# A change to a kernel

A Trainium2 kernel in raw Bass. Each change is traced through the code before it is run; then its result is given, and at the end why.

## The inputs

From the reference program:

~~~python
D_MODEL = 1024
BATCH = 1
SEQ = 256
DEPTH = 1
GRID_W = 64
CTX_LEN = 256
RET_HEADS = 4
RET_DK = 128
RET_DV = 128
RET_CHUNK = 128
WIN_HEADS = 8
WIN_KV_HEADS = 2
WIN_HEAD_DIM = 64
WINDOW = 128
WIN_BLOCK = 128
NA_HEADS = 8
NA_HEAD_DIM = 64
NA_ROWS_MAX = 8
NA_COLS = 16
N_EXPERTS = 16
EXPERT_HIDDEN = 1024
CAPACITY_FACTOR = 2
N_BRANCHES = 3
N_MOD = 6
ROPE_BASE = 10000.0
EPS = 1e-6
NEG_INF = -1e30
RET_QK = RET_HEADS * RET_DK
RET_V = RET_HEADS * RET_DV
WIN_Q = WIN_HEADS * WIN_HEAD_DIM
WIN_KV = WIN_KV_HEADS * WIN_HEAD_DIM
NA_W = NA_HEADS * NA_HEAD_DIM
IN_SPLITS = (('q_r', RET_QK), ('k_r', RET_QK), ('v_r', RET_V), ('g_r', RET_V),
             ('q_w', WIN_Q), ('k_w', WIN_KV), ('v_w', WIN_KV),
             ('q_n', NA_W), ('k_n', NA_W), ('v_n', NA_W),
             ('gates', N_BRANCHES * D_MODEL))
IN_COLS = 2 * RET_QK + 2 * RET_V + WIN_Q + 2 * WIN_KV + 3 * NA_W + N_BRANCHES * D_MODEL
KV_NAMES = ('k_r', 'v_r', 'k_w', 'v_w', 'k_n', 'v_n')
def setup_inputs(seed=0):
    out = dict(first_inputs(seed))
    for name, value in second_inputs(seed + 1).items():
        if name != "x":
            out[name + "_2"] = value
    return out
def setup_inputs(seed=0):
    import zlib
    import numpy as np
    out = dict(_drawn_inputs(seed))
    spreads = {}
    factors = {'b_mod': 3.349,
     'g_mix': 8.0,
     'g_ffn': 7.318,
     'ret_gn': 8.0,
     'win_sink': 8.0,
     'na_rpb': 8.0,
     'nsa_cmp_pos_2': 5.109,
     'nsa_q_gain_2': 8.0,
     'nsa_k_gain_2': 8.0,
     'rg_conv_b_2': 3.7,
     'rg_b_a_2': 64.0,
     'rg_b_x_2': 24.299}
    for name, (base, spread) in spreads.items():
        noise = np.random.default_rng([zlib.crc32(name.encode()), seed]).standard_normal(out[name].shape)
        drawn = base * np.exp(spread * noise) if base else spread * noise
        out[name] = __import__('jax').numpy.asarray(drawn.astype(out[name].dtype))
    for name, factor in factors.items():
        out[name] = (out[name] * factor).astype(out[name].dtype)
    return out
~~~

## The kernel

This version passes the check below. Parts that the changes do not touch are left out, as marked.

~~~python
from contextlib import ExitStack
import concourse.bass as bass
from concourse import mybir
F32 = mybir.dt.float32
F32R = mybir.dt.float32r
U32 = mybir.dt.uint32
ALU = mybir.AluOpType
ACT = mybir.ActivationFunctionType
AX = mybir.AxisListType.X
P = 128
D = 1024
T = 256
KT = D // P
# ... lines 14 to 20 left out
RNN_T = 11
N_CMP = 15
NSA_HEADS = 16
CHUNK = 2048
SLOTS = 12
MOD_BLOCKS = 9
# ... lines 27 to 33 stand in the diff
def lay(table, items):
    at = 0
    for name, width in items:
        table[name] = (at, width)
        at += width
    return at
N_COLS = lay(COLS, [("c_both", 16), ("c_2", 8), ("b_mod", 48), ("ada_b", 96), ("g_mix", 8), ("g_ffn", 8),
                    ("g_final", 8), ("norm1", 16), ("norm2", 16), ("ret_gn", 4), ("decays", 8), ("lam", 11),
                    ("sink", 8), ("q_gain", 1), ("k_gain", 3), ("pos", 32), ("conv_w", 44), ("conv_b", 11),
                    ("b_a", 11), ("b_x", 11)])
N_CONSTS = lay(CONSTS, [("ident", 128), ("ones", 128), ("half_ones", 128), ("rot128", 128), ("rot64", 128),
                        ("cos128", 256), ("sin128", 256), ("cos64", 256), ("sin64", 256), ("win_mask", 512),
                        ("na_mask", 256), ("causal", 128), ("cmp_add", 30), ("cmp_keep", 30), ("own", 512),
# ... lines 47 to 54 stand in the diff
        fill += [("mod", b, k) for k in range(2, KT)] + [("mod_row", b)]
    fill.append(("mod_out", MOD_BLOCKS - 1))
# ... lines 57 to 63 stand in the diff
              ("rot", "kw", 0), ("kn", 0), ("rot", "qw", 0), ("kn", 1), ("rot", "qw", 1),
              ("ret_s", 0, 0), ("ret_s", 0, 1), ("vn", 0), ("ret_s", 1, 0), ("ret_s", 1, 1), ("ret_o", 0), ("vn", 1),
              ("ret_s", 2, 0), ("ret_s", 2, 1), ("ret_o", 1), ("qn", 0), ("ret_s", 3, 0), ("ret_s", 3, 1),
              ("ret_o", 2), ("qn", 1), ("ret_o", 3), ("na_bias",), ("gate", 0), ("ret_mean", 0), ("ret_mean", 1),
              ("gate", 1), ("ret_var", 0), ("gate", 2), ("ret_var", 1)]:
        s.append(x)
        take(FILL_LONG if x[0] in ("kr", "vr", "kvw", "kn", "vn") else FILL_SHORT if x[0] in ("qr", "gr", "qw", "qn", "gate") else 0)
    gates = [("gate", i) for i in range(3, 12)]
    units = 32
    for i in range(units + LAG + 2):
        if i < units:
            s.append(("att_s", i))
        if gates and i % GATE_EVERY == 0:
            s.append(gates.pop(0))
        take(1)
        if 0 <= i - LAG + 1 < units:
            s.append(("att_n", i - LAG + 1))
        if 0 <= i - LAG < units:
            s.append(("att_t", i - LAG))
        if 0 <= i - LAG - 1 < units and (i - LAG - 1) % 2:
            s.append(("att_o", (i - LAG - 1) // 2))
    s += gates
    take(len(fill))
# ... lines 87 to 93 stand in the diff
    s += [("sum_sq", 2), ("apply", 2), ("sum_sq", 3), ("apply", 3)]
    s += [("nkv", 0), ("nkv", 1), ("nqk", 0), ("nqk", 1), ("cmp", 0, 0), ("cmp", 0, 1), ("cmp", 1, 0),
          ("cmp", 1, 1), ("cmp_k",), ("cmp_v",), ("nnorm", 0), ("nnorm", 1)]
    s += [("nqk", 2), ("nqk", 3), ("nnorm", 2), ("nqk", 4), ("nnorm", 3), ("nqk", 5), ("nnorm", 4), ("nv", 0),
          ("nnorm", 5), ("nv", 1), ("nnorm", 6), ("ngate",), ("cmp_s",)]
    units = 2 * NSA_HEADS
    for i in range(units + LAG + 2):
        if i < units:
            s.append(("nsa_s", i))
        if 0 <= i - LAG + 1 < units:
            s.append(("nsa_n", i - LAG + 1))
        if 0 <= i - LAG < units:
            s.append(("nsa_t", i - LAG))
        if 0 <= i - LAG - 1 < units and (i - LAG - 1) % 2:
            s.append(("nsa_o", (i - LAG - 1) // 2))
    s += [("nsa_out", c) for c in range(4)]
    s += [("sum_sq", 4), ("apply", 4)]
    s += [("ffn_in", 0, i) for i in range(FFN_T)] + [("ffn_out", 0, j) for j in range(FFN_T // 2)]
    s += [("ffn_add", 0)]
    s += [("sum_sq", 5), ("apply", 5)]
# ... lines 114 to 117 left out
    s += [("sum_sq", 6), ("apply", 6)]
# ... lines 119 to 123 left out
SPLIT_STEPS = {"kr", "qr", "vr", "gr", "kvw", "qw", "kn", "vn", "qn", "gate", "branch", "mix_out",
               "nkv", "nqk", "nv", "nsa_out", "ffn_in", "ffn_out", "rnn_in", "rnn_out"}
ONE_CHUNK = SPLIT_STEPS | {"mod", "cmp"}
GATE_TILES = gate_tiles()
def chunk_keys(steps):
    keys, seen = [], 0
    for x in steps:
        if x[0] in ONE_CHUNK:
            keys.append(x)
        if x[0] == "experts":
            keys += [("expert", e, c) for e in range(EXPERTS) for c in range(12)]
        if x[0] == "rnn_gate":
            last = max(i for i, g in enumerate(GATE_TILES) if g[0] == x[1]) // 16
            while seen <= last:
                keys.append(("gates", seen))
# ... lines 139 to 146 left out
def plan_ring():
    places, last, fills = [], {}, {}
    for (first, slots, _), (end, _, _) in zip(RING_USE, RING_USE[1:]):
        for c in range(first, end):
            s = slots[(c - first) % len(slots)]
            fills[s] = fills.get(s, 0) + 1
            places.append((s, fills[s], last.get(s)))
# ... lines 154 to 160 left out
def with_splits(steps):
    place, before, uses = {}, {}, [x for x in steps if x[0] in SPLIT_STEPS]
    for u in uses:
# ... lines 164 to 168 left out
        x = mine[1 - n] if len(mine) >= n - 1 else ("apply", 0) if c < FIRST_SECOND else ("sum_sq", 2)
# ... lines 170 to 172 left out
        before.setdefault(x, []).append(("split", u))
# ... lines 174 to 179 left out
def plan_jobs():
    jobs, last, emptied = {}, {}, {"act": 0, "dve": 0}
    turn = [0]
    def add(name, engine, bank=None, counted=True):
# ... lines 184 to 189 left out
        emptied[engine] += 1
        j.emptied = emptied[engine]
        j.before = last.get(bank)
# ... lines 193 to 195 left out
    for x in STEPS:
        k = x[0]
        if k == "mod_row":
            add(x, "act", 7, counted=False)
        if k == "mod_out":
            add(x, "dve")
        if k == "sum_sq":
# ... lines 203 to 214 left out
        elif k in ("rot", "ret_s", "ret_mean", "ret_var", "mix_out", "combine", "nqk", "nnorm", "nv", "cmp_k",
                   "cmp_v", "nsa_out", "affinity"):
            add(x, "dve")
        elif k in ("ret_o", "att_s", "att_t", "router", "nkv", "ngate", "nsa_s", "nsa_t"):
# ... lines 219 to 224 left out
        elif k == "tok_major":
# ... lines 226 to 228 left out
        elif k == "pick":
            add(("pick", "idx"), "dve")
            add(("pick", "gate"), "act")
# ... lines 232 to 253 left out
def build(nc, w, small, out):
    JOBS = {}
    n = 0
    for name, j in plan_jobs().items():
        JOBS[name] = j
# ... lines 259 to 262 left out
    with ctx:
# ... lines 264 to 268 left out
        def sb_twin(name, shape):
            at = -(-nc.sbuf_base // 32) * 32
            t = sb(name, shape)
            twins[t.name] = nc.alloc_sbuf_tensor_at(name + "_r", shape, F32R, offset=at)
# ... lines 273 to 275 left out
        ring = sb_twin("ring", [P, SLOTS, CHUNK])
        H = sb_twin("H", [P, KT, 2 * T])
        arena = sb_twin("arena", [P, 16896])
        X = sb("X", [P, KT, T])
        SQ = H[:, :, T:2 * T]
        H_HI, H_LO = H[:, :, T:2 * T], H[:, :, 0:T]
        cols = sb("cols", [P, N_COLS])
        consts = sb("consts", [P, N_CONSTS])
        wide = sb("wide", [P, KT, 64])
        silu_c = sb("silu_c", [P, 48])
        mod = sb("mod", [P, 48, 2])
# ... lines 287 to 291 left out
        def col(name, i=0, width=1):
            return cols[:, COLS[name][0] + i:COLS[name][0] + i + width]
        def const(name, rows=P):
            return consts[0:rows, CONSTS[name][0]:CONSTS[name][0] + CONSTS[name][1]]
        def room(at, *shape, rows=P):
            size = 1
            for k in shape:
                size *= k
            v = arena[0:rows, at:at + size]
            if len(shape) == 2:
                v = v.rearrange("p (a b) -> p a b", a=shape[0])
            if len(shape) == 3:
                v = v.rearrange("p (a b c) -> p a b c", a=shape[0], b=shape[1])
            return v
        ident, ones, half_ones = const("ident"), const("ones"), const("half_ones")
        q_r, k_r, v_r, g_r = room(0, 4, T), room(1024, 4, 2 * T), room(3072, 4, 512), room(5120, 4, T)
        q_w, k_w, v_w = room(6144, 4, T), room(7168, 512), room(7680, 4, 128)
# ... lines 309 to 315 stand in the diff
        merged, merged_hi = room(1024, KT, T), room(9216, KT, T)
# ... lines 317 to 323 stand in the diff
        ret_sq = ret_p[0]
        probs = ring[:, 11, :].rearrange("p (a b) -> p a b", a=BUFS)
        h_tok, x_e, y_tok = room(0, 2, D), room(2048, KT, (EXPERTS + 1) * CAP), room(6400, 4, D)
        hot, hot_t = room(10496, 2, 512), room(11520, 4, T)
        gate_b = room(12544, 512)
        aff, aff_t = room(13056, 2, 16), room(13088, T, rows=16)
# ... lines 330 to 363 left out
        emptied = {"act": sem("act_emptied"), "dve": sem("dve_emptied")}
        x_landed, ctx_landed, cols_landed = sem("x_landed"), sem("ctx_landed"), sem("cols_landed")
        consts_landed, decay_landed, wide_landed = sem("consts_landed"), sem("decay_landed"), sem("wide_landed")
# ... lines 367 to 369 left out
        silu_ready, mod_done, sq_x, sq_ctx = sem("silu_ready"), sem("mod_done"), sem("sq_x"), sem("sq_ctx")
        sq_ready, std_ready, h_scaled, h_ready = sem("sq_ready"), sem("std_ready"), sem("h_scaled"), sem("h_ready")
        x_final = sem("x_final")
# ... lines 373 to 377 left out
        merged_ready = sem("merged_ready")
# ... lines 379 to 396 left out
        X_JOBS = {1: [("mix_out", c) for c in range(4)], 2: [("combine", p) for p in range(4)],
                  4: [("nsa_out", c) for c in range(4)], 5: [("ffn_add", 0, p) for p in range(4)],
                  6: [("rnn_add", p) for p in range(4)]}
        NORM_GAIN = {0: ("g_mix", 0), 1: ("g_ffn", 0), 3: ("norm1", 0), 4: ("norm2", 0), 5: ("norm1", 8),
# ... lines 401 to 403 left out
        def split_slots(key):
            return ring[:, SPLIT_PLACE[key][0], :], ring[:, slot_of(CHUNK_NO[key]), :]
        def shift_of(ni, k):
            if ni == 0:
                return mod[:, k, 0:1]
            if ni == 1:
                return mod[:, 24 + k, 0:1]
# ... lines 411 to 413 left out
        def _(sp_eng):
            def load(s, source):
                sp_eng.dma_start(ring[:, s, :], source).then_inc(landed[s], 16)
            def rounds(stage):
# ... lines 418 to 420 left out
                source = w[first:first + full * n].rearrange("(r s) p f -> r s p f", s=n)
                with sp_eng.Fori(1, full) as r:
                    for i, s in enumerate(slots):
                        sp_eng.wait_ge(chunk_used, r * n + (first + i + 1 - n))
                        load(s, source[r, i])
                for c in range(first + full * n, end):
# ... lines 427 to 434 stand in the diff
                c = FIRST_GATE + i
                sp_eng.wait_ge(chunk_used, RING[c][2] + 1)
                load(s, w[c])
            rounds(1)
            sp_eng.wait_ge(merged_ready, 4)
            for s in range(6, SLOTS):
                load(s, w[FIRST_EXPERT + s])
            for s in RING_USE[1][1]:
                sp_eng.wait_ge(chunk_used, RING[FIRST_EXPERT + s][2] + 1)
                load(s, w[FIRST_EXPERT + s])
            sp_eng.wait_ge(chunk_used, FIRST_EXPERT)
# ... lines 446 to 448 left out
            for i, s in enumerate(RING_USE[3][1]):
                sp_eng.wait_ge(chunk_used, RING[FIRST_SECOND + i][2] + 1)
                load(s, w[FIRST_SECOND + i])
            rounds(3)
            for p in range(4):
                sp_eng.wait_ge(emptied["dve"], JOBS[("ffn_add", 1, p)].emptied)
                sp_eng.dma_start(out[:, 2 * p:2 * p + 2, :], X[:, 2 * p:2 * p + 2, :]).then_inc(out_landed, 16)
            sp_eng.wait_ge(out_landed, 64)
        @block.gpsimd
        def _(eng):
            nc.gpsimd.memset(silu_c[:, 24:48], 0.0).then_inc(silu_ready, 1)
            eng.dma_start(cols[:, :], small["cols"]).then_inc(cols_landed, 16)
            eng.dma_start(consts[:, :], small["consts"]).then_inc(consts_landed, 16)
            eng.dma_start(decay_in, small["decay"]).then_inc(decay_landed, 16)
            eng.dma_start(wide[:, :, :], small["wide"]).then_inc(wide_landed, 16)
            eng.wait_ge(emptied["dve"], JOBS[("ret_s", 3, 1)].emptied)
            eng.dma_start(bias_n.rearrange("p h k q -> p (h k q)"), small["bias"]).then_inc(bias_landed, 16)
            eng.wait_ge(bias_landed, 16)
            eng.wait_ge(consts_landed, 16)
            mask = const("na_mask").unsqueeze(1).to_broadcast([P, 16, T])
            flat_bias = bias_n.rearrange("p h k q -> p (h k) q")
            nc.gpsimd.tensor_tensor(flat_bias, flat_bias, mask, ALU.add).then_inc(bias_ready, 1)
            eng.wait_ge(emptied["dve"], JOBS[("combine", 3)].emptied)
            eng.dma_start(w2c, small["w2c"]).then_inc(w2_landed, 16)
        @block.tensor
        def _(pe):
# ... lines 475 to 488 left out
            def chunk(key):
                c = CHUNK_NO[key]
                pe.wait_ge(landed[slot_of(c)], 16 * landed_count(c))
                return ring[:, slot_of(c), :].rearrange("p (k n) -> p k n", k=8)
            def begin(name):
                j = JOBS[name]
                if j.before is not None:
                    pe.wait_ge(emptied[j.before.engine], j.before.emptied)
                return bank[j.bank]
            def in_sbuf(name):
                pe.wait_ge(emptied[JOBS[name].engine], JOBS[name].emptied)
            def h_is(ni, k=KT - 1):
                if ni >= 3:
                    pe.wait_ge(h_split, 16 + 8 * (ni - 3) + k + 1)
                else:
                    pe.wait_ge(h_ready, H_COUNT[ni])
# ... lines 505 to 512 left out
            def tiles3(x, act, ni=None):
                hi, lo = split_chunk(x, 8)
                b = begin(x)
                for j in range(2):
                    for k in range(KT):
                        if j == 0 and ni is not None:
                            h_is(ni, k)
                        n = slice(j * P, (j + 1) * P)
                        mm3(b[:, j * T:(j + 1) * T], (hi[:, k, n], lo[:, k, n]), act(k), k == 0, k == KT - 1,
                            job_done if j == 1 and k == KT - 1 else None)
                owed[0] += 1
# ... lines 524 to 540 left out
            def value_tile(x, o, t, n, ends):
                hi, lo = split_chunk(x, 8)
                at = slice(t % 2 * P, t % 2 * P + P)
                for k in range(KT):
                    mm3(o, [y[:, k, at] for y in H0[t // 2]], (hi[:, k, n], lo[:, k, n]), k == 0, k == KT - 1,
# ... lines 546 to 552 left out
            def step_sum_sq(ni):
                if ni == 0:
                    pe.wait_ge(consts_landed, 16)
                    pe.wait_ge(sq_x, 1)
                    pe.wait_ge(sq_ctx, 1)
                b = begin(("sum_sq", ni))
                for k in range(KT):
                    if ni and k % 2 == 0:
                        pe.wait_ge(sq_ready, 4 * (ni - 1) + k // 2 + 1)
                    if ni == 0:
                        mm(b[:, :], ones, sq_0[:, k, :], k == 0, k == KT - 1, job_done if k == KT - 1 else None)
                    else:
                        mm(b[:, 0:T], ones, SQ[:, k, :], k == 0, k == KT - 1, job_done if k == KT - 1 else None)
            def step_mod(blk, k):
                ck = ring[:, slot_of(CHUNK_NO[("mod", blk, k)]), :]
                chunk(("mod", blk, k))
                if blk == 0 and k == 0:
                    pe.wait_ge(silu_ready, 2)
                if k == 0:
                    begin(("mod_row", blk))
                if blk < 3:
                    v = silu_c[:, 2 * k:2 * k + 32]
                else:
                    v = silu_c[:, 16 + k:17 + k].to_broadcast([P, 32])
                for j in range(4):
                    mm(mods[32 * j:32 * j + 32, :], v, ck[:, 512 * j:512 * j + 512], k == 0, k == KT - 1,
                       mod_done if j == 3 and k == KT - 1 else None)
                owed[0] += 1
            def step_mod_out(blk):
                in_sbuf(("mod_row", blk))
                b = begin(("mod_out", blk))
# ... lines 584 to 660 left out
            def step_branch(ch, br):
                hi, lo = split_chunk(("branch", ch, br), 4)
                y = ((y_r_hi, y_r), (y_w, y_w_lo), (y_n, y_n_lo))[br]
                if br == 0:
                    pe.wait_ge(ret_ready, 2)
                else:
                    in_sbuf(("att_o", 7 if br == 1 else 15))
                for p in range(2):
                    b = begin(("branch", ch, br, p))
                    for j in range(2):
                        for k in range(4):
                            n = slice((2 * p + j) * P, (2 * p + j + 1) * P)
                            mm3(b[:, j * T:(j + 1) * T], (hi[:, k, n], lo[:, k, n]), [x[:, k, :] for x in y], k == 0,
# ... lines 674 to 681 stand in the diff
                for j in range(4):
                    tr(b[:, j * P:(j + 1) * P], H[:, 4 * kq + j, t * P:(t + 1) * P], job_done if j == 3 else None)
            def step_router():
                pe.wait_ge(wide_landed, 16)
                b = begin(("router",))
                for t in range(2):
                    for k in range(KT):
                        mm(b[:, t * 16:t * 16 + 16], H[:, k, t * P:(t + 1) * P], wide[:, k, 0:16], k == 0, k == KT - 1,
                           job_done if t == 1 and k == KT - 1 else None)
            def step_affinity():
                pe.wait_ge(aff_ready, 1)
                b = begin(("affinity",))
                for t in range(2):
                    tr(b[0:16, t * P:(t + 1) * P], aff[:, t, :], job_done if t else None)
            def step_pick():
                pe.wait_ge(spread_ready, 1)
                mm(begin(("pick", "idx"))[:, :], ones[0:16, :], spread_i, True, True, job_done)
                mm(begin(("pick", "gate"))[:, :], ones[0:16, :], spread_g, True, True, job_done)
            def step_gather(k):
                if k == 0:
                    for t in range(2):
                        for kq in range(2):
                            in_sbuf(("tok_major", t, kq))
                    in_sbuf(("pick", "idx"))
# ... lines 706 to 713 left out
            def step_experts():
                for b in range(3):
                    j = JOBS["experts"][b]
                    pe.wait_ge(emptied[j.engine], j.emptied)
# ... lines 718 to 722 left out
                with pe.Fori(0, EXPERTS // 4) as i:
                    for u in range(4):
                        pe.wait_ge(x_cur_ready, i * 4 + (u + 1))
                        for k in range(KT):
                            pe.wait_ge(landed[k], i * 64 + 16 * (before[k] + u + 1))
                            for j in range(4):
                                last = mm(bank[0][32 * j:32 * j + 32, :], x_cur[:, k, :],
                                          ring[:, k, 512 * j:512 * j + 512], start=k == 0, stop=k == KT - 1)
# ... lines 731 to 739 left out
                        for c in range(4):
                            s = KT + c
                            pe.wait_ge(landed[s], i * 64 + 16 * (before[s] + u + 1))
                            ck = ring[:, s, :].rearrange("p (k n) -> p k n", k=2)
# ... lines 744 to 764 left out
            def step_nkv(kv):
                tiles3(("nkv", kv), h3, 3)
# ... lines 767 to 816 left out
            def step_cmp_s():
                pe.wait_ge(n_normed, 7)
                for half in range(2):
                    b = begin(("cmp_s", half))
                    rows = slice(64 * half, 64 * half + 64)
                    for qt in range(2):
                        for qi in range(8):
                            gp, at = qi // 4, (qt * 8 + qi) * N_CMP
                            mm(b[:, at:at + N_CMP], qk[rows, 1024 + qi * T + qt * P:1024 + qi * T + (qt + 1) * P],
                               qk[rows, 3072 + gp * N_CMP:3072 + (gp + 1) * N_CMP], True, True,
                               job_done if qt == 1 and qi == 7 else None)
            def step_nsa_s(u):
# ... lines 829 to 833 left out
                for br in range(2):
                    mm(b[:, br * nk:(br + 1) * nk], qk[rows, 1024 + qi * T + qt * P:1024 + qi * T + (qt + 1) * P],
                       qk[rows, br * 512 + gp * T:br * 512 + gp * T + nk], True, True, job_done if br else None)
            def step_nsa_t(u):
# ... lines 838 to 846 left out
                for kt in range(qt + 1):
                    for br in range(2):
                        at = (2 * kt + br) * P
                        tr(b[:, at:at + P], n_p[:, u % BUFS, br * nk + kt * P:br * nk + (kt + 1) * P],
                           job_done if kt == qt and br else None)
            def step_nsa_o(h):
# ... lines 853 to 858 left out
                for br in range(2):
                    mm(b, v_s[br][:, 0, g * 64:g * 64 + 64], pt[:, 0, br, :], False, False)
                for br in range(2):
                    mm(b[:, P:T], v_s[br][:, 1, g * 64:g * 64 + 64], pt[:, 1, br, P:T], False, br == 1,
                       job_done if br else None)
            def step_nsa_out(c):
                if c == 0:
                    in_sbuf(("nsa_o", NSA_HEADS - 1))
                tiles3(("nsa_out", c), lambda k: (o_n[:, k, :], o_lo[:, k, :]))
            def step_ffn_in(l, i):
                tiles3(("ffn_in", l, i), h3, 4 + 2 * l)
            def rows_out(key, j, n_k, act, adds):
# ... lines 871 to 874 left out
                for kk in range(2):
# ... lines 876 to 878 left out
                    for n in range(KT):
                        o = bank[4 + n // 2][:, n % 2 * T:n % 2 * T + T]
                        at = slice(n * P, (n + 1) * P)
                        mm3(o, (hi[:, kk, at], lo[:, kk, at]), act(k), k == 0 and n % 2 == 0, k == n_k - 1,
# ... lines 883 to 888 left out
            def step_rnn_in(i):
                tiles3(("rnn_in", i), h3, 5)
# ... lines 891 to 910 left out
            def whole(name):
                return lambda *a: tiles3((name,) + a, hx)
            parts = {"sum_sq": step_sum_sq, "mod": step_mod, "mod_out": step_mod_out, "kr": step_kr, "rot": step_rot, "qr": whole("qr"),
# ... lines 914 to 917 left out
                     "mix_out": step_mix_out, "tok_major": step_tok_major, "router": step_router,
                     "affinity": step_affinity, "pick": step_pick, "gather": step_gather, "pick_t": step_pick_t,
                     "experts": step_experts, "combine": step_combine, "nkv": step_nkv,
                     "nqk": lambda i: tiles3(("nqk", i), h3), "nnorm": step_nnorm, "nv": step_nv, "ngate": step_ngate, "cmp": step_cmp,
# ... lines 922 to 929 left out
        def _(act):
            f = nc.scalar.activation
            def job(name):
                act.wait_ge(job_done, JOBS[name].no)
                return bank[JOBS[name].bank]
            def takes(i, name):
                assert JOBS[name].engine == "act"
                i.then_inc(emptied["act"], 1)
            def two(b, n=T):
                return b[:, 0:2 * n].rearrange("p (a b) -> p a b", a=2)
            act.dma_start(X[:, :, :], small["x"]).then_inc(x_landed, 16)
            act.dma_start(ctx_in, small["ctx"]).then_inc(ctx_landed, 16)
            def step_sum_sq(ni):
                if ni == 0:
                    act.wait_ge(cols_landed, 16)
                    f(silu_c[:, 0:24], cols[:, 0:24], ACT.Silu).then_inc(silu_ready, 1)
                    act.wait_ge(x_landed, 16)
                    f(sq_0[:, :, 0:T], X[:, :, :], ACT.Square).then_inc(sq_x, 1)
                else:
                    for p in range(4):
                        if ni in X_JOBS:
                            act.wait_ge(emptied["dve"], JOBS[X_JOBS[ni][p]].emptied)
                        else:
                            act.wait_ge(x_final, 2 * p + 2)
                        f(SQ[:, 2 * p:2 * p + 2, :], X[:, 2 * p:2 * p + 2, :], ACT.Square).then_inc(sq_ready, 1)
                n = 2 * T if ni == 0 else T
                act.wait_ge(emptied["dve"], JOBS[("sum_sq", ni)].emptied)
                f(norm_t[:, 1, 0:n], norm_t[:, 0, 0:n], ACT.Sqrt).then_inc(std_ready, 1)
            def step_apply(ni):
                if ni == 2:
                    return
                done = H_COUNT[ni] - (16 if ni == 0 else 8)
                for k in range(KT):
                    act.wait_ge(h_scaled, done + (2 * k + 1 if ni == 0 else k + 1))
# ... lines 964 to 966 left out
                    if ni == 0:
                        f(r(hx_hi[:, k, :]), H[:, k, 0:T], ACT.Identity, bias=shift_of(ni, k)).then_inc(h_ready, 1)
                        act.wait_ge(h_scaled, 2 * k + 2)
                        f(r(hc_hi[:, k, :]), H[:, k, T:2 * T], ACT.Identity, bias=mod[:, k, 1:2]).then_inc(h_ready, 1)
# ... lines 971 to 981 left out
            def step_decay():
# ... lines 983 to 985 left out
                for h in range(R_HEADS):
                    act.wait_ge(decay_arg, h + 1)
                    f(decay_m[:, h, 0:2, :], decay_m[:, h, 0:2, :], ACT.Exp, scale=-1.0)
                    f(decay_m[:, h, 2:4, :], decay_in[:, 1024:1536].rearrange("p (a b) -> p a b", a=2), ACT.Exp,
# ... lines 990 to 992 left out
                    f(ret_p[h % 2][:, 0:2, :], decay_in[:, 1536:2048].rearrange("p (a b) -> p a b", a=2), ACT.Exp,
# ... lines 994 to 1005 left out
            def step_ret_mean(p):
                act.wait_ge(emptied["dve"], JOBS[("ret_mean", p)].emptied)
                f(ret_sq[:, 2 * p:2 * p + 2, :], y_r[:, 2 * p:2 * p + 2, :], ACT.Square).then_inc(ret_sq_ready, 1)
            def step_ret_var(p):
                act.wait_ge(emptied["dve"], JOBS[("ret_var", p)].emptied)
                f(rope_b if p else rope_a, rope_b if p else rope_a, ACT.Sqrt).then_inc(ret_std, 1)
            def step_att_s(u):
# ... lines 1013 to 1015 left out
                if u >= BUFS:
                    act.wait_ge(job_done, JOBS[("att_t", u - BUFS)].no)
# ... lines 1018 to 1022 left out
            def step_att_t(u):
                b = job(("att_t", u))
                i, qt = u // 2, u % 2
                if i >= 2:
                    act.wait_ge(job_done, JOBS[("att_o", i - 2)].no)
                takes(f(probs_t[i % 2][:, :, qt * P:(qt + 1) * P], b[:, :].rearrange("p (a b) -> p a b", a=4),
                        ACT.Copy), ("att_t", u))
            def step_tok_major(t, kq):
                if kq == 0:
                    takes(f(h_tok[:, t, 0:512], job(("tok_major", t, kq))[:, :], ACT.Copy), ("tok_major", t, kq))
            def step_router():
                b = job(("router",))
# ... lines 1035 to 1038 left out
                takes(i, ("router",))
            def step_pick():
                takes(f(gate_b, job(("pick", "gate"))[:, :], ACT.Copy), ("pick", "gate"))
# ... lines 1042 to 1047 left out
            def step_mod_row(blk):
                act.wait_ge(mod_done, blk + 1)
                if blk >= 3:
                    act.wait_ge(job_done, JOBS[("mod_out", blk - 2)].no)
                takes(f(mod_rows(blk), mods[:, :], ACT.Copy), ("mod_row", blk))
            def step_experts():
                with act.Fori(0, EXPERTS) as e:
                    act.wait_ge(gate_up_done, e + 1)
                    f(silu_g[64:P, :], bank[0][0:64, :], ACT.Silu).then_inc(silu_g_ready, 1)
# ... lines 1057 to 1065 left out
            def square_part(i, n):
                f(n_sq[:, i % 2, 0:n], qk[:, i * 512:i * 512 + n], ACT.Square).then_inc(n_sq_ready, 1)
            def step_nqk(i):
                act.wait_ge(emptied["dve"], JOBS[("nqk", i)].emptied)
                square_part(i, 512)
            def step_nnorm(i):
# ... lines 1072 to 1074 left out
                if i == 6:
                    act.wait_ge(emptied["dve"], JOBS[("cmp_k",)].emptied)
                    square_part(6, 30)
                act.wait_ge(emptied["dve"], JOBS[("nnorm", i)].emptied)
# ... lines 1079 to 1081 left out
            def step_cmp(kv, part):
                if part == 1:
                    takes(f(hid_c[:, kv, :, :], job(("cmp", kv))[:, 0:120].rearrange("p (a b) -> p a b", a=2),
                            ACT.Silu), ("cmp", kv))
# ... lines 1086 to 1089 left out
            def step_nsa_s(u):
# ... lines 1091 to 1094 left out
                if u >= BUFS:
                    act.wait_ge(job_done, JOBS[("nsa_t", u - BUFS)].no)
                s = 8 * (u % 4)
                for br in range(2):
                    i = f(n_p[:, u % BUFS, br * nk:(br + 1) * nk], b[:, br * nk:(br + 1) * nk], ACT.Exp,
                          bias=stat[:, s + br:s + br + 1], accum_out=stat[:, s + 2 + br:s + 3 + br])
                takes(i, ("nsa_s", u))
            def step_nsa_t(u):
                h, qt = u // 2, u % 2
                b = job(("nsa_t", u))
                if h >= 2:
                    act.wait_ge(job_done, JOBS[("nsa_o", h - 2)].no)
# ... lines 1107 to 1113 left out
            def step_ffn_in(l, i):
                b = job(("ffn_in", l, i))
                if i >= 2:
                    act.wait_ge(emptied["dve"], JOBS[("ffn_in", l, i - 2)].emptied)
                f(ffn_g[:, i % 2, :], b[:, 0:T], ACT.Silu).then_inc(ffn_silu, 1)
# ... lines 1119 to 1128 left out
            def step_rnn_decay(g):
                tiles, at = RNN_GROUPS[g], own[0]
                act.wait_ge(act_step, at)
# ... lines 1132 to 1135 left out
                for n, i in enumerate(tiles):
                    act.wait_ge(act_step, at + n + 1)
# ... lines 1138 to 1142 left out
            parts = {"sum_sq": step_sum_sq, "apply": step_apply, "split": step_split, "decay": step_decay, "kr": step_kr,
                     "qr": evac("qr", q_r), "gr": evac("gr", g_r, ACT.Silu), "kvw": step_kvw,
                     "qw": evac("qw", q_w, scale=0.125), "qn": evac("qn", q_n, scale=0.125),
                     "gate": evac("gate", gates, ACT.Sigmoid), "ret_o": step_ret_o, "ret_mean": step_ret_mean,
                     "ret_var": step_ret_var, "att_s": step_att_s, "att_t": step_att_t, "tok_major": step_tok_major,
                     "router": step_router, "pick": step_pick, "gather": step_gather, "pick_t": step_pick_t,
                     "experts": step_experts, "mod_row": step_mod_row, "nkv": step_nkv, "nqk": step_nqk,
# ... lines 1150 to 1156 left out
        def _(dve):
# ... lines 1158 to 1163 left out
            def job(name):
                dve.wait_ge(job_done, JOBS[name].no)
                return bank[JOBS[name].bank]
            def takes(i, name):
                assert JOBS[name].engine == "dve"
                i.then_inc(emptied["dve"], 1)
            def taken(name):
                dve.wait_ge(emptied[JOBS[name].engine], JOBS[name].emptied)
# ... lines 1172 to 1175 left out
            def each(a, n):
                return a.unsqueeze(2).to_broadcast([a.shape[0], a.shape[1], n])
            def step_sum_sq(ni):
                if ni == 0:
                    dve.wait_ge(ctx_landed, 16)
                    v.tensor_tensor(sq_0[:, :, T:2 * T], ctx_in, ctx_in, ALU.mult).then_inc(sq_ctx, 1)
                n = 2 * T if ni == 0 else T
                b = job(("sum_sq", ni))
                takes(v.tensor_scalar(norm_t[:, 0, 0:n], b[:, 0:n], 1.0 / D, EPS, ALU.mult, ALU.add), ("sum_sq", ni))
                if ni:
                    finish_std(ni)
            def finish_std(ni):
                n = 2 * T if ni == 0 else T
                dve.wait_ge(std_ready, ni + 1)
                link(v.reciprocal(norm_t[:, 0, 0:n], norm_t[:, 1, 0:n]))
            def step_apply(ni):
                if ni == 0:
                    finish_std(0)
                for k in range(KT):
                    if ni == 2:
                        v.scalar_tensor_tensor(X[:, k, :], X[:, k, :], col("g_final", k), norm_t[:, 0, 0:T], ALU.mult,
                                               ALU.mult).then_inc(x_final, 1)
                        continue
                    v.scalar_tensor_tensor(H[:, k, 0:T], X[:, k, :], mod_a[:, ni, k:k + 1], norm_t[:, 0, 0:T], ALU.mult,
                                           ALU.mult).then_inc(h_scaled, 1)
                    if ni == 0:
                        v.scalar_tensor_tensor(H[:, k, T:2 * T], ctx_in[:, k, :], mod_a[:, 2, k:k + 1],
                                               norm_t[:, 0, T:2 * T], ALU.mult, ALU.mult).then_inc(h_scaled, 1)
                if ni == 2:
                    dve.wait_ge(x_final, 8)
                if ni == 0:
                    for k in range(KT):
                        for c, (hi, shift) in enumerate(((hx_hi, mod[:, k, 0:1]), (hc_hi, mod[:, k, 1:2]))):
# ... lines 1209 to 1221 left out
            def step_decay():
                dve.wait_ge(cols_landed, 16)
                a = cols[:, COLS["decays"][0]:COLS["decays"][0] + 19]
# ... lines 1225 to 1240 left out
                for h in range(R_HEADS):
                    d = decay_m[:, h, 0:2, :].rearrange("p a b -> p (a b)")
                    link(v.tensor_scalar(d, decay_in[:, 0:512], sp[:, 6, h:h + 1], None, ALU.mult))
                    v.scalar_tensor_tensor(d, decay_in[:, 512:1024], sp[:, 6, 4 + h:5 + h], d, ALU.mult,
# ... lines 1245 to 1249 left out
            def gain_of(ni):
                name, at = NORM_GAIN[ni]
                return col(name, at, 8)
            def step_mod_out(blk):
                b = job(("mod_out", blk))[:, :].rearrange("p (i j r) -> p j i r", i=4, j=4)
                if blk < 3:
                    dst = mod[:, 16 * blk:16 * blk + 16, :].rearrange("p (j i) m -> p j i m", j=4)
# ... lines 1257 to 1259 left out
                else:
                    at = 16 * (blk - 3)
                    o = v.tensor_tensor(mod2[:, at:at + 16].rearrange("p (j i) -> p j i", j=4), b[:, :, :, 0],
                                        col("ada_b", at, 16).rearrange("p (j i) -> p j i", j=4), ALU.add)
                takes(o, ("mod_out", blk))
                taken(("mod_out", blk))
                if blk == 0:
                    link(v.scalar_tensor_tensor(mod_a[:, 0, :], mod[:, 8:16, 0], 1.0, gain_of(0), ALU.add, ALU.mult))
                    link(v.scalar_tensor_tensor(mod_a[:, 2, :], mod[:, 8:16, 1], 1.0, gain_of(0), ALU.add, ALU.mult))
                elif blk == 2:
                    link(v.scalar_tensor_tensor(mod_a[:, 1, :], mod[:, 32:40, 0], 1.0, gain_of(1), ALU.add, ALU.mult))
                elif blk == MOD_BLOCKS - 1:
                    for ni in (3, 4, 5, 6):
                        at = SHIFT2[ni] + 8
                        link(v.scalar_tensor_tensor(mod_a[:, ni, :], mod2[:, at:at + 8], 1.0, gain_of(ni), ALU.add,
                                                    ALU.mult))
            def rope(name, dst, n, size):
# ... lines 1277 to 1286 left out
                taken(name)
# ... lines 1288 to 1291 left out
            def step_rot(what, p):
                dst, n, size = {"kr": (k_r[:, 2 * p:2 * p + 2, 0:T], 2, 128), "qr": (q_r[:, 2 * p:2 * p + 2, :], 2, 128),
                                "kw": (k_w[:, 0:T], 1, 64), "qw": (q_w[:, 2 * p:2 * p + 2, :], 2, 64)}[what]
                if what == "kr" and p == 0:
                    dve.wait_ge(consts_landed, 16)
# ... lines 1297 to 1308 left out
            def step_ret_s(h, kp):
                b = job(("ret_s", h, kp))
                if h >= 2 and kp == 0:
                    dve.wait_ge(job_done, JOBS[("ret_o", h - 2)].no)
# ... lines 1313 to 1349 left out
            def step_att_n(u):
                na = att_unit(u)[0]
                s = 8 * (u % 4)
                taken(("att_s", u))
# ... lines 1354 to 1366 left out
                takes(v.tensor_tensor(r(lo[rows, t, :]), b, r(hi[rows, t, :]), ALU.subtract), ("att_o", i))
            def step_branch(ch, br):
                if ch == 0 and br == 0:
                    taken(("gate", 11))
                for p in range(2):
                    name = ("branch", ch, br, p)
# ... lines 1373 to 1384 stand in the diff
                        v.tensor_tensor(r(m), m, r(hi), ALU.subtract).then_inc(merged_ready, 1)
            def add_to_x(name, gain, at):
                b = job(name)
                for j in range(2):
                    i = v.scalar_tensor_tensor(X[:, at + j, :], b[:, j * T:(j + 1) * T], gain(at + j), X[:, at + j, :],
                                               ALU.mult, ALU.add)
                takes(i, name)
                taken(name)
            def step_mix_out(c):
                add_to_x(("mix_out", c), lambda n: mod[:, 16 + n, 0:1], 2 * c)
            def step_tok_major(t, kq):
                if kq == 1:
                    takes(v.tensor_copy(h_tok[:, t, 512:1024], job(("tok_major", t, kq))[:, :]), ("tok_major", t, kq))
            def step_router():
                b = job(("router",))
                v.tensor_reduce(stat[:, 0:2], b[:, 0:32].rearrange("p (t e) -> p t e", t=2), AX, ALU.max,
                                negate=True).then_inc(aff_max, 1)
                taken(("router",))
                link(v.reciprocal(stat[:, 4:6], stat[:, 2:4]))
                v.tensor_tensor(aff, aff, each(stat[:, 4:6], 16), ALU.mult).then_inc(aff_ready, 1)
            def step_affinity():
                takes(v.tensor_copy(aff_t, job(("affinity",))[0:16, 0:T]), ("affinity",))
                taken(("affinity",))
# ... lines 1408 to 1416 left out
            def step_pick():
                b = job(("pick", "idx"))
                for t in range(2):
                    i = v.tensor_scalar(hot[:, t, :], b[:, :], const("token")[:, t:t + 1], None, ALU.is_equal)
                takes(i, ("pick", "idx"))
# ... lines 1422 to 1424 left out
            def step_experts():
                taken(("gather", 7))
                taken(("gather", 6))
# ... lines 1428 to 1443 left out
            def step_pick_t(t):
                if t == 0:
                    taken(("pick", "gate"))
                    taken(("pick", "idx"))
                    v.tensor_tensor(hot_g, hot, over(gate_b, 2), ALU.mult).then_inc(hot_g_ready, 1)
            def step_combine(p):
                add_to_x(("combine", p), lambda n: mod[:, 40 + n, 0:1], 2 * p)
            def step_nkv(kv):
                taken(("nkv", kv))
# ... lines 1453 to 1486 left out
            def step_cmp_s():
# ... lines 1488 to 1497 left out
                taken(("cmp_s", 1))
# ... lines 1499 to 1508 left out
                taken(("ngate",))
# ... lines 1510 to 1522 left out
            def step_nsa_n(u):
# ... lines 1524 to 1526 left out
                taken(("nsa_s", u))
# ... lines 1528 to 1550 left out
            def step_rnn_in(i):
                if i == 0:
                    link(v.memset(u_in[:, :, 0:3], 0.0))
                taken(("rnn_in", i))
# ... lines 1555 to 1569 left out
            def step_rnn_scan(g):
                for i in RNN_GROUPS[g]:
                    dve.wait_ge(rnn_sqrt, i + 1)
                    link(v.tensor_tensor(inp[:, i, :], inp[:, i, :], thr[:, i, :], ALU.mult))
                    dve.wait_ge(job_done, JOBS[("rnn_gate", min(i + 1, RNN_T - 1))].no)
# ... lines 1575 to 1581 left out
            parts = {"sum_sq": step_sum_sq, "apply": step_apply, "split": step_split, "decay": step_decay,
                     "mod_out": step_mod_out,
                     "rot": step_rot, "vr": values("vr", v_r), "vn": values("vn", v_n), "kvw": step_kvw, "kn": step_kn,
                     "ret_s": step_ret_s, "ret_mean": step_ret_mean, "ret_var": step_ret_var, "att_s": step_att_s,
                     "att_n": step_att_n, "att_o": step_att_o, "branch": step_branch, "mix_out": step_mix_out,
                     "tok_major": step_tok_major, "router": step_router, "affinity": step_affinity, "pick": step_pick,
# ... lines 1588 to 1601 left out
def weight_stream(np, i):
# ... lines 1603 to 1612 left out
    for c, (name, *a) in enumerate(CHUNKS):
        if name == "mod":
# ... lines 1615 to 1626 left out
        elif name == "mix_out":
# ... lines 1628 to 1637 left out
        elif name == "nqk":
            m = nsa_in[:, 0:1024][:, nsa_head]
            cols = (nsa_in[:, 1536:1792], nsa_in[:, 2048:2304])[a[0]] if a[0] < 2 else \
                m[:, 256 * (a[0] - 2):256 * (a[0] - 1)]
            w[c] = cut(cols, 8)
# ... lines 1643 to 1679 left out
def constant_pack(np):
# ... lines 1681 to 1708 left out
    consts = np.concatenate([parts[n].astype(f) for n in CONSTS], axis=1)
    key = (p[:, None, None] + P * np.arange(2)[None, :, None])
    decay = np.concatenate([x.reshape(P, -1) for x in (np.maximum(k - key, 0), np.maximum(key - k, 0), k + T - key,
                                                       T - k + key)], axis=1)
    return consts, decay.astype(f)
def kernel(**inputs):
# ... lines 1715 to 1718 left out
    consts, decay = constant_pack(np)
# ... lines 1720 to 1727 left out
    arrays = {
        "w": weight_stream(np, i), "cols": column_pack(np, i), "consts": consts, "decay": decay,
# ... lines 1730 to 1741 left out
~~~

## The check

Each version is built for the chip and then run in the instruction-level simulator with its race detector on. The run must end, and the outputs must be finite and agree with the reference within bounds. A version can fail by a data race, a semaphore race, a deadlock, NaN or inf, wrong values, a read of memory that it has not written, or a refusal by the build. The simulator fills memory that was never written with NaN and refuses most reads of bytes that still belong to an earlier tile. The race detector takes semaphore waits and drains, with what follows from them, as order. Queue order serves between TensorE's matmuls and transposes, except in the row-tile case below; on another engine it does not order a compute instruction's write after an earlier compute instruction's read, whatever the distance. It also counts as data races, when nothing orders them, two engines on one PSUM bank and 32-partition quadrant, reads included; two matmuls from different row tiles of one tiling mode into one bank and quadrant; and two Pool instructions in which different Q7 cores both read or both write the same 16 partitions, the cores being counted from each operand's start partition. A wait on an engine's compute instruction covers its earlier compute instructions. Most reads of SBUF or PSUM bytes last written under another tensor's name are refused, padding included.

## Change 1, to the kernel above

~~~diff
--- before.py
+++ after.py
@@ -27,7 +27,7 @@
 LAG = 3
 RNN_GROUPS = [range(0, 3), range(3, 7), range(7, RNN_T)]
 BUFS = LAG + 1
-FILL_START, FILL_LONG, FILL_SHORT, GATE_EVERY = 4, 3, 2, 2
+FILL_START, FILL_LONG, FILL_SHORT, GATE_EVERY = 6, 3, 1, 2
 COLS = {}
 CONSTS = {}
 DECAY = {}
@@ -47,8 +47,7 @@
                         ("token", 2)])
 N_DECAY = lay(DECAY, [("ahead", 512), ("behind", 512), ("ctx_f", 512), ("ctx_b", 512)])
 def plan_steps():
-    s = [("sum_sq", 0), ("decay",)]
-    s += [("mod", 0, k) for k in range(KT)] + [("mod_row", 0), ("mod_out", 0)]
+    s = [("mod", 0, k) for k in range(KT)] + [("mod_row", 0), ("sum_sq", 0), ("mod_out", 0)]
     fill = []
     for b in range(1, MOD_BLOCKS):
         fill += [("mod", b, k) for k in range(2)] + ([("mod_out", b - 1)] if b > 1 else [])
@@ -57,7 +56,7 @@
     def take(n):
         for _ in range(min(n, len(fill))):
             s.append(fill.pop(0))
-    s.append(("apply", 0))
+    s += [("apply", 0), ("decay",)]
     take(FILL_START)
     for x in [("kr", 0), ("kr", 1), ("qr", 0), ("qr", 1), ("vr", 0), ("rot", "kr", 0), ("vr", 1), ("rot", "kr", 1),
               ("gr", 0), ("rot", "qr", 0), ("gr", 1), ("rot", "qr", 1), ("kvw",), ("qw", 0), ("qw", 1),
@@ -87,7 +86,8 @@
     s += [("branch", ch, b) for ch in range(2) for b in range(3)]
     s += [("mix_out", c) for c in range(4)]
     s += [("sum_sq", 1), ("apply", 1)]
-    s += [("tok_major", t, kq) for t in range(2) for kq in range(2)] + [("router",), ("affinity",), ("pick",)]
+    s += [("router",), ("tok_major", 0, 0), ("affinity",)]
+    s += [("tok_major", t, kq) for t, kq in ((0, 1), (1, 0), (1, 1))] + [("pick",)]
     s += [("gather", k) for k in range(KT)] + [("pick_t", t) for t in range(2)]
     s += [("experts",)]
     s += [("combine", p) for p in range(4)]
@@ -309,7 +309,7 @@
         q_n, k_n, v_n = room(8192, 4, T), room(9216, 4, 512), room(11264, 4, 512)
         hx_hi = room(13312, KT, T)
         probs_t = [room(1024 + 1024 * i, 4, T) for i in range(2)]
-        decay_in = room(13312, N_DECAY)
+        decay_in = room(9216, N_DECAY)
         rope_a, rope_b = room(15872, 2, T), room(16384, 2, T)
         y_r, y_w, y_n = q_r, q_w, q_n
         y_r_hi, y_w_lo, y_n_lo = room(3072, 4, T), room(4096, 4, T), room(5120, 4, T)
@@ -317,7 +317,7 @@
         ctx_in = room(1024, KT, T)
         gates = ring[:, 6:9, :].rearrange("p a b -> p (a b)").rearrange("p (a b) -> p a b", b=T)
         hc_hi = ring[:, 7, :].rearrange("p (a b) -> p a b", b=T)
-        sq_0 = ring[:, 6:8, :].rearrange("p a b -> p (a b)").rearrange("p (a b) -> p a b", b=2 * T)
+        sq_0 = ring[:, 10:12, :].rearrange("p a b -> p (a b)").rearrange("p (a b) -> p a b", b=2 * T)
         decay_m = ring[:, 9:11, :].rearrange("p a b -> p (a b)").rearrange("p (h k q) -> p h k q", h=4, k=4)
         bias_n = ring[:, 9:11, :].rearrange("p a b -> p (a b)").rearrange("p (h k q) -> p h k q", h=8, k=2)
         ret_p = [ring[:, 11, 1024 * i:1024 * i + 1024].rearrange("p (k q) -> p k q", k=4) for i in range(2)]
@@ -427,8 +427,6 @@
                     sp_eng.wait_ge(chunk_used, c - n + 1)
                     load(slot_of(c), w[c])
             for c, s in enumerate(RING_USE[0][1]):
-                if s == 6:
-                    sp_eng.wait_ge(emptied["dve"], JOBS[("sum_sq", 0)].emptied)
                 load(s, w[c])
             rounds(0)
             for i, s in enumerate(RING_USE[1][1]):
@@ -674,8 +672,11 @@
                                 k == 3, job_done if j == 1 and k == 3 else None)
                 owed[0] += 1
             def step_mix_out(c):
-                pe.wait_ge(merged_ready, 4)
-                tiles3(("mix_out", c), lambda k: (merged_hi[:, k, :], merged[:, k, :]))
+                def act(k):
+                    if c == 0:
+                        pe.wait_ge(merged_ready, k // 2 + 1)
+                    return merged_hi[:, k, :], merged[:, k, :]
+                tiles3(("mix_out", c), act)
             def step_tok_major(t, kq):
                 h_is(1)
                 b = begin(("tok_major", t, kq))
@@ -1373,12 +1374,13 @@
                     at = 4 * ch + 2 * p
                     g = gates[:, 8 * br + at:8 * br + at + 2, :]
                     takes(v.tensor_tensor(g, g, two(job(name)), ALU.mult), name)
-                if br == 2:
-                    taken(name)
-                    for p in range(2):
-                        at = 4 * ch + 2 * p
-                        m = merged[:, at:at + 2, :]
+                taken(name)
+                for p in range(2 if br else 0):
+                    at = 4 * ch + 2 * p
+                    m = merged[:, at:at + 2, :]
+                    if br == 1:
                         link(v.tensor_tensor(m, gates[:, at:at + 2, :], gates[:, 8 + at:10 + at, :], ALU.add))
+                    else:
                         link(v.tensor_tensor(m, m, gates[:, 16 + at:18 + at, :], ALU.add))
                         hi = merged_hi[:, at:at + 2, :]
                         link(v.tensor_copy(r(hi), m))
~~~

### Trace

1. The diff, hunk by hunk.
 - `FILL_START` 4 to 6, `FILL_SHORT` 2 to 1: placement of later `mod` blocks.
 - `plan_steps` head: was `sum_sq 0, decay, mod 0 0..7, mod_row 0, mod_out 0`; now `mod 0 0..7, mod_row 0, sum_sq 0, mod_out 0`.
 - `decay` moves behind `apply 0`.
 - After `apply 1`: `router`, one `tok_major`, `affinity`, three `tok_major`, `pick`.
 - `decay_in`: arena 13312 to arena 9216, 2048 floats.
 - `sq_0`: ring slots 6 and 7 to slots 10 and 11.
 - Sync queue: the wait before loading slot 6 is removed.
 - `step_mix_out` (PE): the single wait for `merged_ready` 4 becomes `k // 2 + 1` in chunk 0.
 - `step_branch` (DVE): `merged` is formed at br 1 and finished at br 2.

2. The fill constants shift `mod` steps only through `plan_steps`, from which jobs and chunk keys are derived. `fill` is exhausted by `take(len(fill))`. Bank and slot assignment is in left-out lines; nothing printed conflicts with it.

3. The new head of `STEPS` involves PE, ACT and DVE.
 - PE, first trip: `step_mod(0, 0)` calls `chunk(...)`, then `if blk == 0 and k == 0: pe.wait_ge(silu_ready, 2)`.
 - Two increments of `silu_ready` are printed. One is Pool's `memset(silu_c[:, 24:48], 0.0).then_inc(silu_ready, 1)`, which comes at once.
 - The other is ACT's `f(silu_c[:, 0:24], cols[:, 0:24], ACT.Silu).then_inc(silu_ready, 1)`, inside `step_sum_sq` under `if ni == 0`.
 - The value 2 therefore needs ACT to enter `step_sum_sq(0)`.

4. Question: what does ACT do before `step_sum_sq(0)`?
 - Its `parts` holds `"mod_row": step_mod_row`, and no printed entry is for plain `mod`.
 - In list order ACT meets `("mod_row", 0)` first: `act.wait_ge(mod_done, blk + 1)`, which is `mod_done` at least 1.
 - `mod_done` is incremented only by the PE matmul `mod_done if j == 3 and k == KT - 1`, in `step_mod(0, 7)`.
 - PE has not passed `silu_ready` 2 at k = 0. `silu_ready` stands at 1, `mod_done` at 0.
 - ACT waits for PE, and PE waits for ACT.

5. Can something break this cycle?
 - The two DMA starts printed ahead of ACT's steps (`x`, `ctx`) touch neither semaphore.
 - DVE in `step_sum_sq(0)` computes its half of `sq_0`, increments `sq_ctx`, then waits for the job's `job_done`. It never increments `silu_ready`.
 - Sync loads ring slots and at the end stores `X` to `out`; it raises neither semaphore.
 - The old list put `sum_sq 0` ahead of `mod_row 0`, so ACT produced the silu before waiting. No hunk moves the silu out of `step_sum_sq`.
 - The loop that dispatches ACT's `parts` is in left-out lines; `plan_jobs` walks `for x in STEPS`, and its counts of `emptied` presume that order on each engine. The cycle stands on the printed lines.

6. `sq_0` at slots 10 and 11 overlaps `decay_m` (9 and 10) and `ret_p` (11).
 - PE reads `sq_0` in `sum_sq 0`. DVE takes that job before `apply 0`, and `decay` comes later on DVE.
 - ACT waits on `emptied["dve"]` of `sum_sq 0` before its own later `decay`.
 - Both writers are behind PE's reads. The slot list of stage 0 is left out, so whether an early load enters 10 or 11 is not visible.
 - With `sq_0` gone from slot 6, the removed wait guarded nothing else that is printed.

7. `decay_in` at 9216..11264 shares bytes with `k_n` and `merged_hi`.
 - The DMA lands at the start. `ctx_in` is 1024..3072 and `hx_hi` 13312..15360, so `apply 0` no longer destroys it before `decay`.
 - Could DVE write `k_n` while ACT still reads `decay_in`? ACT's `decay` precedes its work for `kr`, but which bank hands that order to the `kn` job is in left-out lines. No conflict is visible here.

8. `router` now precedes every `tok_major`. Who orders its reads of `H` after `apply 1`?
 - `h_is(1)` stands in `step_tok_major`, formerly run first on PE.
 - `step_router` prints `pe.wait_ge(wide_landed, 16)`, then `begin(("router",))`, then matmuls on `H[:, k, ...]`.
 - `begin` waits only for the emptying of an earlier job's bank, and no job lies between `sum_sq 1` and `router`. The latest it could wait for is DVE's evacuation of `sum_sq 1`, which precedes `apply 1`.
 - DVE's `scalar_tensor_tensor(H[:, k, 0:T], ...)` in `apply 1` is thus unordered with the router's reads. This would be a data race, reached far later than step 4.

9. `step_mix_out`: `merged_ready` rises once per pair in the order at = 0, 2, 4, 6.
 - For k = 0 and 1 the wait is 1, for k = 2 and 3 it is 2, for k = 6 and 7 it is 4. Each covers its pair, and chunks 1 to 3 come after 4 has been reached.
 - Sync's `merged_ready` 4 still matches four increments.

10. `step_branch`: at ch 0, br 1 DVE writes `merged` at 1024..2048, where `probs_t[0]` lies.
 - PE's last `att_o` precedes the branch matmuls. `job(name)` waits on `job_done` of the branch, and a wait on an engine's compute instruction covers its earlier compute instructions.
 - At br 1 the br 0 products are behind the br 0 `taken(name)`, and the br 1 products behind the current one. That write is ordered.

11. Ranking: the `silu_ready` and `mod_done` cycle is met at the first PE matmul and holds on every schedule. The missing `h_ready` wait before `router` lies behind it and would not be reached. The forecast is that the run stops with PE on `silu_ready` 2 and ACT on `mod_done` 1.

Verdict before the run: it deadlocks (chance of passing: 2 in 100).

### Result

The version deadlocked.

~~~text
DeadlockException: Deadlock detected!
simulate(): machine quiescent with 57 timeline(s) still parked — deadlock:
  core 0 I-10453: parked on SemWait { wait: SyncWait { sync_type: semaphore, id: 132, ant_name: Some("mod_done"), wait_mode: sem_ge_imm, wait_value: Some(1), wait_reg: None }, receive_overhead_ns: 8 }
  core 0 I-11984: parked on SemWait { wait: SyncWait { sync_type: semaphore, id: 113, ant_name: Some("job_done"), wait_mode: sem_ge_imm, wait_value: Some(1), wait_reg: None }, receive_overhead_ns: 7 }
[cut]
~~~

## Trying a fix

Steps 3 and 4 found it: the message's `mod_done` wait for 1 is ACT in `step_mod_row(0)`, before its silu. `job_done` 1 is likely DVE's; PE's own line is cut. The silu must precede ACT's steps. Step 8's missing `h_is(1)` in `step_router` needs mending too.

~~~diff
--- before.py
+++ after.py
@@ -684,4 +684,5 @@
                     tr(b[:, j * P:(j + 1) * P], H[:, 4 * kq + j, t * P:(t + 1) * P], job_done if j == 3 else None)
             def step_router():
+                h_is(1)
                 pe.wait_ge(wide_landed, 16)
                 b = begin(("router",))
@@ -941,8 +942,8 @@
             act.dma_start(X[:, :, :], small["x"]).then_inc(x_landed, 16)
             act.dma_start(ctx_in, small["ctx"]).then_inc(ctx_landed, 16)
+            act.wait_ge(cols_landed, 16)
+            f(silu_c[:, 0:24], cols[:, 0:24], ACT.Silu).then_inc(silu_ready, 1)
             def step_sum_sq(ni):
                 if ni == 0:
-                    act.wait_ge(cols_landed, 16)
-                    f(silu_c[:, 0:24], cols[:, 0:24], ACT.Silu).then_inc(silu_ready, 1)
                     act.wait_ge(x_landed, 16)
                     f(sq_0[:, :, 0:T], X[:, :, :], ACT.Square).then_inc(sq_x, 1)
~~~

`silu_ready` reaches 2 from Pool and ACT alone, so PE finishes `mod 0` and ACT passes `mod_done` 1 before squaring `X`. The order `sum_sq 0` then needs is forward only. `h_is(1)` puts the router's reads of `H` behind `apply 1`. The remaining risk is memory that left-out lines place: `mod_rows`, the split slots, and readers of `decay_in` or ring slots 10 and 11 in the new order. Chance of passing: 77 in 100.

The patched version passed the check.

The pass confirms that the silu ahead of ACT's steps opens the cycle; the patched version was not run on a chip. The silu need only precede ACT's `mod_done` wait in `step_mod_row(0)`; ahead of all of ACT's steps is one place that does so. The patch cures the fault and keeps the new step order, and ACT's square of `X` still stands behind `mod_row 0`. `h_is(1)` in `step_router` was not tested alone; the one left in `step_tok_major` now repeats it. The placements named as a risk rest on left-out lines.

## Why change 1 failed

The rule is that no wait may depend on an increment queued behind it, directly or through another engine's queue; it follows from the code. Before the change `sum_sq 0` stood first in the list, so ACT gave the silu before any `mod_done` wait. The Trainium skill's page "Debugging Trainium Hangs" names an unsatisfiable set of semaphore waits as a cause of hangs, so a chip would hang too.

The trace in hindsight. The forecast was right. Step 4 decided it, with step 5 ruling out another source for `silu_ready`.

Step 8's second fault, `router` reading `H` without `h_is(1)`, lies behind the deadlock, and no run reached it unmended. The patched version does not have it, because `h_is(1)` now opens `step_router`.

Step 5 rested on a left-out dispatch loop, which the message supports. Steps 2, 6 and 7 left bank and slot assignments open in left-out lines. The pass of the patched version, which leaves those placements as they were, agrees with them in the simulator only.

To carry over. When a step list that drives several engines is reordered, follow each engine's queue through its waits and check that the increment each one needs is not queued behind that same wait, directly or through the waits of other engines. When a consumer moves to the front of its group, check that the wait held by the former first step moves with it, or that another wait gives the same order.
